# A change to a kernel

A Trainium2 kernel in Tile for eight cores. Each change is traced through the code before it is run; then its result is given, and at the end why.

## The inputs

From the reference program:

~~~python
D_MODEL = 1024
BATCH = 1
SEQ = 512
DEPTH = 2
GRID_W = 64
CTX_LEN = 256
ROPE_THETA = 10000.0
NORM_EPS = 1e-6
SUBLN_EPS = 1e-5
LN_EPS = 1e-5
Q_BLOCK = 128
A_GROUPS = 8
A_WIDTH = D_MODEL // 2
A_GROUP_DIM = A_WIDTH // A_GROUPS
A_CHUNK = 128
B_HEADS = 4
B_HEAD_DIM = 64
B_V_DIM = 2 * B_HEAD_DIM
B_WIDTH = B_HEADS * B_V_DIM
B_QK = B_HEADS * 2 * B_HEAD_DIM
EVEN_IN = 3 * A_WIDTH + 2 * B_QK + 2 * B_WIDTH
EVEN_MIX = A_WIDTH + B_WIDTH
EVEN_SPLITS = (A_WIDTH, 2 * A_WIDTH, 3 * A_WIDTH, 3 * A_WIDTH + B_QK,
               3 * A_WIDTH + 2 * B_QK, 3 * A_WIDTH + 2 * B_QK + B_WIDTH)
C_HEADS = 8
C_NOPE = 128
C_ROPE = 64
C_V = 128
C_Q_RANK = 256
C_KV_RANK = 128
C_WIDTH = C_HEADS * C_V
ODD_IN = C_Q_RANK + C_KV_RANK + C_ROPE + C_WIDTH
ODD_SPLITS = (C_Q_RANK, C_Q_RANK + C_KV_RANK, C_Q_RANK + C_KV_RANK + C_ROPE)
N_EVEN = (DEPTH + 1) // 2
N_ODD = DEPTH // 2
kernel_name = 'hybrid_gmlp_diffattn_mla_prefix_dit'
F32 = jnp.float32
~~~

The reference program's inputs, by name, type and shape, before any split over the cores:

~~~text
x: bfloat16 [1, 512, 1024]
c: bfloat16 [1, 1024]
ctx: bfloat16 [1, 256, 1024]
c_ctx: bfloat16 [1024]
norm_w: bfloat16 [2, 1024]
ada_w: bfloat16 [2, 1024, 3072]
ada_b: bfloat16 [2, 3072]
even_w_in: bfloat16 [1, 1024, 3584]
a_ws: bfloat16 [1, 8, 128, 128]
a_bs: bfloat16 [1, 8, 128]
a_ln_w: bfloat16 [1, 512]
a_ln_b: bfloat16 [1, 512]
b_lq1: bfloat16 [1, 64]
b_lk1: bfloat16 [1, 64]
b_lq2: bfloat16 [1, 64]
b_lk2: bfloat16 [1, 64]
b_subln_w: bfloat16 [1, 128]
even_w_out: bfloat16 [1, 1024, 1024]
odd_w_in: bfloat16 [1, 1024, 1472]
c_q_norm_w: bfloat16 [1, 256]
c_wq_b: bfloat16 [1, 256, 1536]
c_kv_norm_w: bfloat16 [1, 128]
c_wkv_b: bfloat16 [1, 128, 2048]
odd_w_out: bfloat16 [1, 1024, 1024]
final_w: bfloat16 [1024]
~~~

## The kernel

This version passes the check below. Parts that the changes do not touch are left out, as marked.

~~~python
import math
import numpy as np
import concourse.bass as bass
from concourse import mybir
from concourse.libnrt import PhysicalAddress, get_dma_mask_from_physical, logical_to_physical_core_id
BF = mybir.dt.bfloat16
FH = mybir.dt.float16
F32 = mybir.dt.float32
ACT = mybir.ActivationFunctionType
OP = mybir.AluOpType
AX = mybir.AxisListType
GROUPS = [list(range(8))]
CORES = ("core_a", "core_b", "hbm")
PAIRS = ("core_a", "core_b")
P = 128
LAM_INIT = 0.8 - 0.6 * math.exp(-0.3 * 0)
# ... lines 17 to 82 left out
def kernel(tc, ins, outs):
# ... lines 84 to 92 left out
    def after(dma, inst):
        tc.add_manual_dep(dma.ins, inst.ins.name,
                          mybir.DependencyInfo(mybir.DependencyClass.Sync, mybir.DependencyReason.DATA),
                          reason="paced load")
    from contextlib import ExitStack
    with ExitStack() as st:
        sb = st.enter_context(tc.sbuf_pool(name="sb", bufs=1))
        wk = st.enter_context(tc.sbuf_pool(name="wk", bufs=2))
        pbig = st.enter_context(tc.psum_pool(name="pbig", bufs=2))
        pacc = st.enter_context(tc.psum_pool(name="pacc", bufs=2))
        ptr = st.enter_context(tc.psum_pool(name="ptr", bufs=1))
        pts = st.enter_context(tc.psum_pool(name="pts", bufs=1))
        st.enter_context(tc.manual_schedule(engines={E.PE, E.Activation, E.DVE, E.Pool, E.SP}))
        def big(name, shape=(P, 2, 512), dt=F32):
            return pbig.tile(list(shape), dt, name=name, tag="big")
        def acc(name, shape=(P, 512), dt=F32):
            return pacc.tile(list(shape), dt, name=name, tag="acc")
        turn = [0]
        def trp(name, shape, dt=F32):
            n = int(np.prod(shape[1:])) * mybir.dt.size(dt)
            turn[0] ^= 1
            if turn[0] or n > 1536:
                turn[0] = 1
                return ptr.tile(list(shape), dt, name=name, tag="tr")
            return pts.tile(list(shape), dt, name=name, tag="ts")
        dz = sb.tile([P, P], BF, name="dz")
        def warm(n, out):
            for _ in range(n):
                nc.tensor.matmul(out, dz[:], dz[:], start=True, stop=True)
        def tile(name, shape, dt=F32, tag=None):
            return sb.tile(list(shape), dt, name=name, tag=tag or name)
        mm = nc.tensor.matmul
        V, A, G = nc.vector, nc.scalar, nc.gpsimd
# ... lines 126 to 131 left out
        cmat = tile("cmat", [P, 2 * P], FH)
        A.dma_start(out=cmat[:], in_=c_mat[:, 0:2 * P])
        rowsA = tile("rowsA", [22, P], BF)
        A.dma_start(out=rowsA[0:16, :], in_=ins["norm_w"].rearrange("l (b c) -> (l b) c", c=P))
        A.dma_start(out=rowsA[16:22, :], in_=ins["ada_b"].rearrange("l (b c) -> (l b) c", c=P))
        xt = tile("xt", [P, 3, 1024], BF, "xt")
        xl_v = ins["x"][0].rearrange("(f t p) d -> p f t d", f=2, p=P)
        xc_v = ins["ctx"][0].rearrange("(f p) d -> p f d", p=P)
# ... lines 140 to 148 stand in the diff
        W = {}
        def load_seg(nm):
            W[nm] = tile("W_" + nm, [P, 8, P], BF)
            return nc.sync.dma_start(out=W[nm][:], in_=wv[:, :, SRC[nm], bass.ds(hb, 1), :].rearrange("p k h c -> p k (h c)"))
        chalf = tile("chalf", [P, 224])
        cm2 = tile("cm2", [P, 3 * P], FH)
        rowsB = tile("rowsB", [13, P], BF)
        aws = tile("aws", [P, 2, P], BF)
        bs2 = tile("bs2", [2, P], BF)
        lnb = tile("lnb", [P, P], BF)
        lv = tile("lv", [1, 4, 64], BF)
        for i, nm in enumerate(["b_lq1", "b_lk1", "b_lq2", "b_lk2"]):
            G.dma_start(out=lv[:, i, :], in_=ins[nm][:, :])
        mhalf = tile("mhalf", [P, 4])
        G.memset(mhalf[:], -0.5)
        ones = tile("ones", [P, P], BF)
        G.memset(ones[:], 1.0)
        hones = tile("hones", [P, P], BF)
        G.memset(hones[:], 0.5)
        eps6 = tile("eps6", [P, 1])
        G.memset(eps6[:], 1e-6)
        one1 = tile("one1", [1, P])
        G.memset(one1[:], 1.0)
        idh = cmat[:, 0:P]
        roth = cmat[:, P:2 * P]
        sel2 = cm2[0:2, 0:P]
        idb = tile("idb", [P, P], BF)
        G.tensor_copy(idb[:], idh)
        idf = tile("idf", [P, P])
        G.tensor_copy(idf[:], idh)
        def rsqrt_ms(out, ss, n, eps):
            w = ss.shape[-1]
            G.tensor_scalar(out=out, in0=ss, scalar1=1.0 / n, scalar2=eps, op0=OP.mult, op1=OP.add)
            G.tensor_tensor(out=out, in0=out, in1=mhalf[0:ss.shape[0], 0:w], op=OP.pow)
        lp = tile("lp", [1, 2, 64])
        G.dma_start(out=rowsB[0:1, :], in_=ins["b_subln_w"][:, :])
        G.dma_start(out=rowsB[1:2, :], in_=ins["a_ln_w"][:, :])
        G.dma_start(out=rowsB[2:4, :], in_=ins["c_q_norm_w"][0].rearrange("(b c) -> b c", c=P))
        G.dma_start(out=rowsB[4:5, :], in_=ins["c_kv_norm_w"][:, :])
        G.dma_start(out=rowsB[5:13, :], in_=ins["final_w"].rearrange("(b c) -> b c", c=P))
        G.dma_start(out=bs2[:], in_=ins["a_bs"][0])
        condf = tile("condf", [P, 2, 8])
        V.tensor_copy(condf[:], cond[:])
        cth = tile("cth", [P, 2, 8])
        A.activation(out=cth[:], in_=condf[:], func=ACT.Tanh, scale=0.5)
        V.scalar_tensor_tensor(out=condf[:], in0=cth[:], scalar=1.0, in1=condf[:], op0=OP.add, op1=OP.mult)
        sc = tile("sc", [P, 8, 2], FH)
        V.tensor_scalar(out=sc[:], in0=condf[:].rearrange("p c k -> p k c"), scalar1=0.5, scalar2=None, op0=OP.mult)
# ... lines 197 to 202 stand in the diff
        nlam1 = tile("nlam1", [1, 1])
        V.tensor_tensor(out=nlam1[:], in0=le[:, 1:2], in1=le[:, 0:1], op=OP.subtract)
        V.tensor_scalar(out=nlam1[:], in0=nlam1[:], scalar1=-LAM_INIT, scalar2=None, op0=OP.add)
        def ada_mm(w, layer, n=0):
            pmt = trp("pm%d" % layer, (P, 136)) if layer == 0 else acc("pm1", (P, 136))
            pm = pmt[:, 0:6].rearrange("p (a b) -> p a b", a=3)
            warm(n, pmt[:, 8:136])
            for j in range(3):
                for k in range(8):
                    mm(pm[:, j, :], w[:, k, j * P:(j + 1) * P], sc[:, k, :], start=(k == 0), stop=(k == 7))
            return pm
        nlam = tile("nlam", [P, 1])
        def ada_mine(pm, layer):
            mine = tile("mine%d" % layer, [P, 3, 2])
# ... lines 217 to 222 stand in the diff
        V.tensor_copy(vcA[:], vr[:])
        lps = acc("lps", (P, 1))
# ... lines 225 to 255 stand in the diff
        nc.sync.dma_start(out=chalf[:], in_=c_half[bass.ds(half, 1), :, :].rearrange("a p c -> p (a c)"))
        load_seg("q")
        load_seg("av")
        load_seg("au")
# ... lines 260 to 272 stand in the diff
        for i, tb in enumerate([cosT, sinT]):
            G.tensor_tensor(out=tb[:], in0=chalf[:, 72 * i:72 * i + 4].unsqueeze(2).to_broadcast([P, 4, 64]),
                            in1=chalf[:, 72 * i + 8:72 * i + 72].unsqueeze(1).to_broadcast([P, 4, 64]), op=OP.mult)
# ... lines 276 to 284 stand in the diff
        xm = tile("xm", [P, 8, 384], FH)
# ... lines 286 to 291 stand in the diff
        for k in range(8):
            if k < 6:
                A.activation(out=xm[:, k, 256:384], in_=xB[:, k, :], func=ACT.Identity, scale=s0[:, k, 1:2], bias=m0[:, k, 1:2])
# ... lines 295 to 301 stand in the diff
                mm(ps, W[seg][:, k, :], xm[:, k, :], start=(k == 0), stop=(k == 7))
        def rope_rest(seg, ps, dst):
            pre = wk.tile([P, 256], FH, name="pre", tag="pre")
            A.copy(pre[:], ps[:, 0:256])
            A.copy(dst[:, 256:384], ps[:, 256:384])
            t1 = wk.tile([P, 256], F32, name="t1", tag="t1")
            V.tensor_tensor(out=t1[:], in0=ps[:, 0:256], in1=cosF, op=OP.mult)
            pr = acc("pr_" + seg, (P, 256))
            mm(pr[:], roth, pre[:], start=True, stop=True)
            t2 = wk.tile([P, 256], F32, name="t2", tag="t2")
            V.tensor_tensor(out=t2[:], in0=pr[:], in1=sinF, op=OP.mult)
            return V.tensor_tensor(out=dst[:, 0:256], in0=t1[:], in1=t2[:], op=OP.add)
# ... lines 314 to 327 stand in the diff
        for t in range(3):
            for k in range(8):
                mm(ps[:, t, :], xm[:, k, t * P:(t + 1) * P], W["av"][:, k, :], start=(k == 0), stop=(k == 7))
        for t in range(3):
            A.activation(out=gv[:, t, :], in_=ps[:, t, :], func=ACT.Gelu, accum_out=st_[:, 0, t:t + 1])
        for t in range(3):
            j2 = wk.tile([P, P], F32, name="j2", tag="j2")
            V.scalar_tensor_tensor(out=j2[:], in0=gv[:, t, :], scalar=1.0, in1=gv[:, t, :], op0=OP.mult, op1=OP.mult,
                                   accum_out=st_[:, 1, t:t + 1])
# ... lines 337 to 339 left out
        xo_c = ins["ctx"][0].rearrange("(f s j) d -> s f j d", f=2, s=8)
        for f in range(2):
            nc.sync.dma_start(out=xown[48 * f:48 * f + 32, :], in_=xo_l[bass.ds(pid, 1), f, :, :].rearrange("s j d -> (s j) d"))
            nc.sync.dma_start(out=xown[48 * f + 32:48 * f + 48, :], in_=xo_c[bass.ds(pid, 1), f, :, :].rearrange("s j d -> (s j) d"))
        ckr = tile("ckr", [P, 2, 96])
# ... lines 345 to 351 stand in the diff
        sendA = tile("sendA", [P, 8, 48], BF)
        recA = tile("recA", [P, 8, 48], BF)
        recB = tile("recB", [P, 8, 48], BF)
        ev1 = tile("ev1", [P, 8, 3, 2])
# ... lines 356 to 360 left out
        def at_s(t, hfs=(0, 1), ms_=(0, 1)):
            if t not in S0:
                S0[t] = [big("S"), big("S")]
            for m in ms_:
                for hf in hfs:
                    ql = qT[64 * m:64 * m + 64, t * P:(t + 1) * P]
                    lo, hi = (0, 384) if t < 2 else (256, 384)
                    mm(S0[t][m][:, hf, 0:hi - lo], ql, kT[hf][64 * m:64 * m + 64, lo:hi], start=True, stop=True)
        nm8s = {}
        def at_max(t, m):
            n = 384 if t < 2 else 128
            nm = wk.tile([P, 1], F32, name="nm", tag="nm", bufs=4)
            V.reduce_max(out=nm[:], in_=S0[t][m][:, :, 0:n], axis=AX.XY, negate=True)
            nm8 = wk.tile([P, 1], F32, name="nm8", tag="nm8", bufs=4)
            V.tensor_scalar(out=nm8[:], in0=nm[:], scalar1=0.125, scalar2=None, op0=OP.mult)
            nm8s[t, m] = nm8
        def at_exp(t, m):
            n = 384 if t < 2 else 128
            if m == 0:
                sm[t] = wk.tile([P, 2], F32, name="sm", tag="sm")
            e = wk.tile([P, 2, 384], BF, name="e%d" % m, tag="e%d" % m)
            A.activation(out=e[:, :, 0:n], in_=S0[t][m][:, :, 0:n], func=ACT.Exp, scale=0.125, bias=nm8s[t, m][:],
                         accum_out=sm[t][:, m:m + 1])
            es[t, m] = e
        D0 = {}
        def at_diag(t):
            rc = wk.tile([P, 2], F32, name="rc", tag="rc")
            V.reciprocal(rc[:], sm[t][:])
            D = wk.tile([P, 2, P], BF, name="D", tag="D")
            V.tensor_scalar(out=D[:, 0, :], in0=idb[:], scalar1=rc[:, 0:1], scalar2=None, op0=OP.mult)
            V.tensor_scalar(out=D[:, 1, :], in0=idb[:], scalar1=rc[:, 1:2], scalar2=nlam[:], op0=OP.mult, op1=OP.mult)
            D0[t] = D
        pTs = {}
        def at_tr(t):
            pTs[t] = wk.tile([P, 2, 3, P], BF, name="pT", tag="pT")
            hn = 3 if t < 2 else 1
            for hf in range(2):
                tp = acc("pTp", (P, 3, P))
                for i in range(hn):
                    for m in range(2):
                        mm(tp[:, i, :], es[t, m][:, hf, i * P:(i + 1) * P], D0[t][:, m, :], start=(m == 0), stop=(m == 1))
                A.copy(pTs[t][:, hf, 0:hn, :], tp[:, 0:hn, :])
        def at_o(t):
            O = trp("O", (P, P))
            n = 3 if t < 2 else 1
            for hf in range(2):
                for i in range(n):
                    mm(O[:], pTs[t][:, hf, i, :], Vt[hf][:, i if t < 2 else 2, :], start=(hf == 0 and i == 0), stop=(hf == 1 and i == n - 1))
            Ot[t] = O
        post = {}
        def at_post(t, hold=None):
            if hold is not False:
                O = Ot[t]
                so = wk.tile([P, 1], F32, name="so", tag="so")
                j2 = wk.tile([P, P], F32, name="j2", tag="j2")
                A.activation(out=j2[:], in_=O[:], func=ACT.Square, accum_out=so[:])
                ro = wk.tile([P, 1], F32, name="ro", tag="ro")
                rsqrt_ms(ro[:], so[:], 128.0, 1e-5)
                post[t] = (O, ro)
                if hold:
                    return None
            O, ro = post[t]
            on = wk.tile([P, P], FH, name="on", tag="on")
            V.tensor_scalar(out=on[:], in0=O[:], scalar1=ro[:], scalar2=None, op0=OP.mult)
            op_ = acc("onT", (P, P), FH)
            nc.tensor.transpose(op_[:], on[:], idh)
            return V.scalar_tensor_tensor(out=send_cols(sendB, t), in0=tok_cols(op_[:], t), scalar=wsub[:],
                                          in1=tok_cols(zg[:, t * P:(t + 1) * P], t), op0=OP.mult, op1=OP.mult)
        def pair_send(cc, sem, dst, src):
            for arm in tc.SwitchCoreId([E.Pool], n=256):
                rank = arm.logical % 8
                pa = PhysicalAddress.from_phys(logical_to_physical_core_id(arm.logical - rank + (rank ^ 1), arm.node_id_4), node_id=arm.node_id_4)
                cc.remote_dma(dst, src, remote_sem=sem, pid=pa.pnc, routing_id=pa.rid,
                              dma_engine_mask=get_dma_mask_from_physical(arm.pa.phys, pa.phys))
        with tc.collective(replica_groups=GROUPS, shared_outs=[kT[1][:], Vt[1][:], stall[:]], sems=3) as cc:
            rk, rv, r = cc.sems
            pair_send(cc, rk, kT[1][:], kT[0][:])
            at_s(0, hfs=(0,))
            ps_au = trp("ps_au", (P, 384))
            proj(ps_au[:], "au")
            gu = tile("gu", [P, 384])
            A.activation(out=gu[:], in_=ps_au[:], func=ACT.Gelu)
            A.preload_act_table_set("exp_and_others")
            inc = cc.remote_dma_broadcast_einops(stall[:], st_[:].rearrange("p a b -> p (a b)"), remote_sem=r, repeat="R p f -> S p R f")
            cc.wait_inc(rk, 16, acquire=[kT[1][:]])
# ... lines 446 to 548 stand in the diff
            xoT = tile("xoT", [P, 8, 96], BF)
            A.copy(xoT[:], xop[:])
            A.preload_act_table_set("natural_log_exp_and_others")
            def expand(name, src, dt=F32, eng=G):
                t = tile(name, [P, 8, 2, 48], dt)
                for f in range(2):
# ... lines 555 to 569 stand in the diff
        nc.sync.dma_start(out=wq[:], in_=ins["c_wq_b"][0].rearrange("(k p) c -> p k c", p=P))
        W1z = tile("W1z", [P, 8, 1024], BF)
# ... lines 572 to 591 stand in the diff
        ms = pts.tile([P, 96], F32, name="ms", tag="ts")
# ... lines 593 to 599 stand in the diff
        for k in range(8):
            down(k, t1h[:, k, :], k == 0, False)
        for q in range(4):
            sl = slice(2 * q, 2 * q + 2)
            V.tensor_tensor(out=h1[:, sl, :], in0=Hq[q][:], in1=g0e[:, sl, :], op=OP.mult)
            (G if q < 2 else V).tensor_tensor(out=h1[:, sl, :], in0=h1[:, sl, :], in1=xoT[:, sl, :], op=OP.add)
            A.activation(out=hsq[:, sl, :], in_=h1[:, sl, :], func=ACT.Square)
            for bb in (2 * q, 2 * q + 1):
                mm(ms[:], ones[:], hsq[:, bb, :], start=(bb == 0), stop=(bb == 7))
        tab = tile("tab", [P, 4, 2, 2, 32])
        for f in range(2):
            for u in range(2):
                G.tensor_tensor(out=tab[:, :, u, f, :], in0=chalf[:, 144 + 4 * f:148 + 4 * f].unsqueeze(2).to_broadcast([P, 4, 32]),
                                in1=chalf[:, 152 + 32 * u:184 + 32 * u].unsqueeze(1).to_broadcast([P, 4, 32]), op=OP.mult)
        wqr = tile("wqr", [P, 2, P], BF)
        G.tensor_copy(wqr[:, :, 0:64], wq[:, :, 128:192])
        wsrc = wq[:, :, 128:192].rearrange("p k (s a b) -> p k s a b", s=2, a=2)
        wdst = wqr[:, :, 64:128].rearrange("p k (s a b) -> p k s a b", s=2, a=2)
        for a in range(2):
            G.tensor_copy(wdst[:, :, :, a, :], wsrc[:, :, :, 1 - a, :])
        for q in range(2):
            V.tensor_tensor(out=h1s[:, 4 * q:4 * q + 4, :], in0=h1[:, 4 * q:4 * q + 4, :], in1=s1e[:, 4 * q:4 * q + 4, :], op=OP.mult)
        lnv = tile("lnv", [P, 96])
        A.activation(out=lnv[:], in_=ms[:], func=ACT.Ln, scale=1.0 / 1024, bias=eps6[:])
        rs = tile("rs", [P, 96])
        A.activation(out=rs[:], in_=lnv[:], func=ACT.Exp, scale=-0.5)
# ... lines 626 to 632 left out
        A.activation(out=dsq[:], in_=dn[:, 0:3, :], func=ACT.Square)
# ... lines 634 to 643 left out
        A.activation(out=lnd[:], in_=msd[:], func=ACT.Ln, scale=1.0 / 128, bias=eps6[:])
        rd = tile("rd", [P, 2, 96])
        A.activation(out=rd[:], in_=lnd[:], func=ACT.Exp, scale=-0.5)
# ... lines 647 to 649 left out
        V.tensor_tensor(out=k1t[:], in0=krp[:], in1=ckr[:], op=OP.mult)
        V.tensor_tensor(out=skv[:, 1, :], in0=k1t[:, 0, :], in1=k1t[:, 1, :], op=OP.add)
        V.scalar_tensor_tensor(out=skv[:, 0, :], in0=dn[:, 0, :], scalar=vcB[:, 4:5], in1=rd[:, 0, :], op0=OP.mult, op1=OP.mult)
        for k in range(2):
            gate_q = V.scalar_tensor_tensor(out=sq[:, k, :, :], in0=dn[:, 1 + k, :].rearrange("p (f j) -> p f j", f=2)[:, :, 0:32],
                                            scalar=vcB[:, 2 + k:3 + k], in1=rd[:, 1, :].rearrange("p (f j) -> p f j", f=2)[:, :, 0:32],
                                            op0=OP.mult, op1=OP.mult)
        A.preload_act_table_set("exp_and_others")
        Wo1 = tile("Wo1", [P, 8, 1024], BF, "xt")
        wo1v = ins["odd_w_out"][0].rearrange("(k p) c -> p k c", p=P)
        for i in range(4):
            d = nc.sync.dma_start(out=Wo1[:, 2 * i:2 * i + 2, :], in_=wo1v[:, 2 * i:2 * i + 2, :])
            if i == 0:
                after(d, gate_q)
        KV = tile("KV", [P, 2, 8, 96], FH)
        CQ = tile("CQ", [P, 2, 8, 64], FH)
        with tc.collective(replica_groups=GROUPS, shared_outs=[KV[:], CQ[:]], sems=2) as cc:
            ra, rb = cc.sems
            inc = cc.remote_dma_broadcast_einops(KV[:], skv[:], remote_sem=ra, repeat="R p a c -> S p a R c")
            inc2 = cc.remote_dma_broadcast_einops(CQ[:], sq[:].rearrange("p a f j -> p a (f j)"), remote_sem=rb, repeat="R p a c -> S p a R c")
            cc.wait_inc(ra, inc, acquire=[KV[:]])
            cc.wait_inc(rb, inc2, acquire=[CQ[:]])
# ... lines 672 to 688 stand in the diff
        kn = tile("kn", [P, 2, 384], FH)
        kp = big("kp")
        for j in range(2):
            mm(kp[:, j, 0:384], wkv[:, 0:P], ckvT[:, 384 * j:384 * j + 384], start=True, stop=True)
        A.copy(kn[:, 0, :], kp[:, 0, 0:384])
# ... lines 694 to 707 stand in the diff
        rO = tile("rO", [P, 8, 64], BF)
        S1, e1, sm1 = {}, {}, {}
        def l1_s(t):
            S1[t] = big("S1")
            for j in range(2):
                mm(S1[t][:, j, 0:384], qn[:, t * P:(t + 1) * P], kn[:, j, :], start=True, stop=False)
                mm(S1[t][:, j, 0:384], qr[:, t * P:(t + 1) * P], krT[:, 384 * j:384 * j + 384], start=False, stop=True)
        nm1 = {}
        def l1_max(t):
            nm = wk.tile([P, 1], F32, name="nm", tag="nm", bufs=4)
            V.reduce_max(out=nm[:], in_=S1[t][:, :, 0:384], axis=AX.XY, negate=True)
            nm8 = wk.tile([P, 1], F32, name="nm8", tag="nm8", bufs=4)
            V.tensor_scalar(out=nm8[:], in0=nm[:], scalar1=isq, scalar2=None, op0=OP.mult)
            nm1[t] = nm8
        def l1_exp(t):
            e = wk.tile([P, 2, 384], BF, name="e0", tag="e0")
            sm1[t] = wk.tile([P, 1], F32, name="sm1", tag="sm1")
            A.activation(out=e[:], in_=S1[t][:, :, 0:384], func=ACT.Exp, scale=isq, bias=nm1[t][:], accum_out=sm1[t][:])
            e1[t] = e
        D1, p1 = {}, {}
        def l1_diag(t):
            rc = wk.tile([P, 1], F32, name="rc1", tag="rc1")
            V.reciprocal(rc[:], sm1[t][:])
            D1[t] = wk.tile([P, P], FH, name="D1", tag="D1")
            V.tensor_scalar(out=D1[t][:], in0=idh, scalar1=rc[:], scalar2=None, op0=OP.mult)
        tps = {}
        def l1_tr(t):
            for hf in range(2):
                tps[hf] = acc("pTp", (P, 3, P))
                for i in range(3):
                    mm(tps[hf][:, i, :], e1[t][:, hf, i * P:(i + 1) * P], D1[t][:], start=True, stop=True)
        def l1_ev(t):
            p1[t] = wk.tile([P, 2, 3, P], BF, name="pT", tag="pT")
            A.copy(p1[t][:, 0], tps[0][:])
            V.tensor_copy(p1[t][:, 1], tps[1][:])
        def l1_o(t):
            O = trp("O1", (P, P))
            for j in range(6):
                mm(O[:], V1[:, j, :], p1[t][:, j // 3, j % 3, :], start=(j == 0), stop=(j == 5))
            A.copy(sO[:, 2 * t:2 * t + 2, :].rearrange("p s j -> p (s j)"), O[:])
# ... lines 748 to 755 stand in the diff
            for j in range(3):
# ... lines 757 to 764 stand in the diff
        l1_max(2)
        l1_s(3)
        l1_ev(0)
        l1_exp(2)
        l1_o(0)
# ... lines 770 to 786 stand in the diff
            (r,) = cc.sems
            inc = cc.remote_dma_broadcast_einops(rO[:], sO[:], remote_sem=r, rearrange="R p S f -> S p R f")
            H2 = [acc("H2a", (P, 4, 64)), acc("H2b", (P, 4, 64))]
            warm(24, H2[0][:].rearrange("p a b -> p (a b)")[:, 0:P])
            cc.wait_inc(r, inc, acquire=[rO[:]])
        og = tile("og", [P, 8, 64], BF)
        for q in range(2):
            V.scalar_tensor_tensor(out=og[:, 4 * q:4 * q + 4, :], in0=rO[:, 4 * q:4 * q + 4, :], scalar=0.5,
                                   in1=zs[:, 4 * q:4 * q + 4, :], op0=OP.mult, op1=OP.mult)
# ... lines 796 to 799 left out
        ss2p = pts.tile([64, 1], F32, name="ss2p", tag="ts")
        fT = [big("fT0", (P, 4, P)), big("fT1", (P, 4, P))]
        for b in range(8):
            for i in range(8):
                mm(H2[b // 4][:, b % 4, :], Wo1[:, i, b * P:(b + 1) * P], og[:, i, :], start=(i == 0), stop=(i == 7))
        for q in range(2):
            sl = slice(4 * q, 4 * q + 4)
            V.tensor_tensor(out=h2[:, sl, :], in0=H2[q][:], in1=m1[:, 16 + 4 * q:20 + 4 * q, 0:1].to_broadcast([P, 4, 64]), op=OP.mult)
# ... lines 808 to 816 left out
        A.activation(out=ln2[:], in_=ss2p[:], func=ACT.Ln, scale=1.0 / 1024, bias=eps6[0:64, :])
        r2 = tile("r2", [64, 1])
        A.activation(out=r2[:], in_=ln2[:], func=ACT.Exp, scale=-0.5)
        A.activation(out=fo[:, 0:512], in_=fT[0][0:64, :, :].rearrange("p a b -> p (a b)"), func=ACT.Copy, scale=r2[:])
        V.tensor_scalar(out=fo[:, 512:1024], in0=fT[1][0:64, :, :].rearrange("p a b -> p (a b)"), scalar1=r2[:], scalar2=None, op0=OP.mult)
        ov = outs[0][0].rearrange("(f s j) d -> f j s d", f=2, s=8)
        with tc.collective(replica_groups=GROUPS, shared_outs=[fall[:]], sems=1) as cc:
            (r,) = cc.sems
# ... lines 825 to 827 left out
            for arm in tc.SwitchCoreId([E.Pool], n=256):
                rank = arm.logical % 8
                pa = PhysicalAddress.from_phys(logical_to_physical_core_id(arm.logical - rank, arm.node_id_4), node_id=arm.node_id_4)
                if rank:
                    cc.remote_dma(fall[:, rank, :], fo[:], remote_sem=r, pid=pa.pnc, routing_id=pa.rid,
                                  dma_engine_mask=get_dma_mask_from_physical(arm.pa.phys, pa.phys))
                else:
                    cc.wait_entry_barrier(synchronizes=[fall[:]])
                    cc.wait_inc(r, total, acquire=[fall[:]])
# ... lines 837 to 840 left out
~~~

## The check

Each version is built for the chip and then run in the instruction-level simulator with its race detector on. The run must end, and the outputs must be finite and agree with the reference within bounds. A version can fail by a data race, a semaphore race, a deadlock, NaN or inf, wrong values, a read of memory that it has not written, or a refusal by the build. The simulator fills memory that was never written with NaN and refuses most reads of bytes that still belong to an earlier tile. Tile gives a tile its slot at its first write; tiles of one tag take their slots in the order in which the code first writes them, while other ready work may be reordered; a deadlock over slots is found when the kernel is built. The race detector takes semaphore waits and drains, with what follows from them, as order. Queue order serves between TensorE's matmuls and transposes, except in the row-tile case below; on another engine it does not order a compute instruction's write after an earlier compute instruction's read, whatever the distance. It also counts as data races, when nothing orders them, two engines on one PSUM bank and 32-partition quadrant, reads included; two matmuls from different row tiles of one tiling mode into one bank and quadrant; and two Pool instructions in which different Q7 cores both read or both write the same 16 partitions, the cores being counted from each operand's start partition. A wait on an engine's compute instruction covers its earlier compute instructions. Most reads of SBUF or PSUM bytes last written under another tensor's name are refused, padding included.

## Change 1, to the kernel above

~~~diff
--- before.py
+++ after.py
@@ -140,9 +140,9 @@
         def load_x(t):
             nc.sync.dma_start(out=xt[:, t:t + 1, :], in_=xl_v[:, bass.ds(half, 1), t:t + 1, :].rearrange("p f t d -> p (f t) d"))
         load_x(0)
+        load_x(1)
         ada0 = tile("ada0", [P, 8, 384], BF)
         nc.sync.dma_start(out=ada0[:], in_=aw[0].rearrange("(p k) c -> p k c", k=8))
-        load_x(1)
         nc.sync.dma_start(out=xt[:, 2:3, :], in_=xc_v[:, bass.ds(half, 1), :])
         wv = ins["even_w_in"][0].rearrange("(k p) (s h c) -> p k s h c", p=P, s=7, h=4)
         SRC = {"au": 0, "av": 1, "az": 2, "q": 3, "k": 4, "bv": 5, "bz": 6}
@@ -197,6 +197,25 @@
         V.tensor_tensor(out=lp[:], in0=lv[:, 0:4:2, :], in1=lv[:, 1:4:2, :], op=OP.mult)
         ls = tile("ls", [1, 2])
         V.reduce_sum(out=ls[:], in_=lp[:], axis=AX.X)
+        ss0 = tile("ss0", [P, 3])
+        r0 = tile("r0", [P, 3])
+        xh = {}
+        xA = big("xA", (P, 2, 8, P), FH)
+        xB = acc("xB", (P, 8, P), FH)
+        xp = {0: xA[:, 0], 1: xA[:, 1], 2: xB[:]}
+        def x_sq(t):
+            junk = wk.tile([P, 1024], BF, name="junk", tag="junk")
+            A.activation(out=junk[:], in_=xt[:, t, :], func=ACT.Square, accum_out=ss0[:, t:t + 1])
+        def x_h(t):
+            xh[t] = wk.tile([P, 1024], FH, name="xh", tag="xh", bufs=3)
+            V.tensor_scalar(out=xh[t][:], in0=xt[:, t, :], scalar1=r0[:, t:t + 1], scalar2=None, op0=OP.mult)
+        def x_tr(t):
+            for k in range(8):
+                nc.tensor.transpose(xp[t][:, k, :], xh[t][:, k * P:(k + 1) * P], idh)
+        x_sq(0)
+        rsqrt_ms(r0[:, 0:1], ss0[:, 0:1], 1024.0, 1e-6)
+        x_sq(1)
+        rsqrt_ms(r0[:, 1:2], ss0[:, 1:2], 1024.0, 1e-6)
         le = tile("le", [1, 2])
         A.activation(out=le[:], in_=ls[:], func=ACT.Exp)
         A.preload_act_table_set("gelu_and_others")
@@ -217,6 +236,8 @@
             i = V.tensor_tensor(out=mine[:], in0=pm,
                                 in1=vcA[:, 16 + 3 * layer:19 + 3 * layer].unsqueeze(2).to_broadcast([P, 3, 2]), op=OP.add)
             return mine, i
+        wt = trp("wt", (P, P))
+        warm(44, wt[:])
         vr = trp("vrA", (P, 22), BF)
         nc.tensor.transpose(vr[:], rowsA[:], idb[0:22, 0:22])
         vcA = tile("vcA", [P, 22])
@@ -225,31 +246,20 @@
         mm(lps[:], one1[:], nlam1[:], start=True, stop=True)
         V.tensor_copy(nlam[:], lps[:])
         ev0 = tile("ev0", [P, 8, 3, 2])
-        ss0 = tile("ss0", [P, 3])
-        r0 = tile("r0", [P, 3])
-        xh = {}
-        xA = big("xA", (P, 2, 8, P), FH)
-        xB = acc("xB", (P, 8, P), FH)
-        xp = {0: xA[:, 0], 1: xA[:, 1], 2: xB[:]}
-        def x_sq(t):
-            junk = wk.tile([P, 1024], BF, name="junk", tag="junk")
-            if t == 2:
-                V.scalar_tensor_tensor(out=junk[:], in0=xt[:, t, :], scalar=1.0, in1=xt[:, t, :], op0=OP.mult, op1=OP.mult,
-                                       accum_out=ss0[:, t:t + 1])
-            else:
-                A.activation(out=junk[:], in_=xt[:, t, :], func=ACT.Square, accum_out=ss0[:, t:t + 1])
-        def x_h(t):
-            xh[t] = wk.tile([P, 1024], FH, name="xh", tag="xh", bufs=3)
-            V.tensor_scalar(out=xh[t][:], in0=xt[:, t, :], scalar1=r0[:, t:t + 1], scalar2=None, op0=OP.mult)
-        def x_tr(t):
-            for k in range(8):
-                nc.tensor.transpose(xp[t][:, k, :], xh[t][:, k * P:(k + 1) * P], idh)
-        x_sq(0)
-        rsqrt_ms(r0[:, 0:1], ss0[:, 0:1], 1024.0, 1e-6)
+        kps = trp("ps_k", (P, 384))
         x_h(0)
+        x_h(1)
         x_tr(0)
-        kps = trp("ps_k", (P, 384))
+        x_tr(1)
         pm0 = ada_mm(ada0, 0)
+        vr = trp("vrB", (P, 13), BF)
+        nc.tensor.transpose(vr[:], rowsB[:], idb[0:13, 0:13])
+        vcB = tile("vcB", [P, 13])
+        V.tensor_copy(vcB[:], vr[:])
+        wsub = tile("wsub", [P, 1])
+        G.tensor_scalar(out=wsub[:], in0=vcB[:, 0:1], scalar1=0.5 * (1.0 - LAM_INIT), scalar2=None, op0=OP.mult)
+        wln = tile("wln", [P, 1])
+        G.tensor_scalar(out=wln[:], in0=vcB[:, 1:2], scalar1=0.5, scalar2=None, op0=OP.mult)
         mine0, gate0 = ada_mine(pm0, 0)
         d = load_seg("k")
         after(d, gate0)
@@ -260,13 +270,11 @@
         nc.sync.dma_start(out=cm2[:], in_=c_mat[:, 2 * P:5 * P])
         nc.sync.dma_start(out=aws[:], in_=ins["a_ws"][0].rearrange("g p q -> p g q"))
         nc.sync.dma_start(out=lnb[:], in_=ins["a_ln_b"][:, :].to_broadcast([P, P]))
-        x_sq(1)
         x_sq(2)
         with tc.collective(replica_groups=GROUPS, shared_outs=[ev0[:]], sems=1) as cc:
             (r,) = cc.sems
             inc = cc.remote_dma_broadcast_einops(ev0[:], mine0[:], remote_sem=r, repeat="R p j c -> S p R j c")
-            for t in (1, 2):
-                rsqrt_ms(r0[:, t:t + 1], ss0[:, t:t + 1], 1024.0, 1e-6)
+            rsqrt_ms(r0[:, 2:3], ss0[:, 2:3], 1024.0, 1e-6)
             cc.wait_inc(r, inc, acquire=[ev0[:]])
         cosT = tile("cosT", [P, 4, 64])
         sinT = tile("sinT", [P, 4, 64])
@@ -276,9 +284,8 @@
         m0 = ev0[:].rearrange("p r j c -> p (r j) c")
         cosF = cosT[:].rearrange("p a b -> p (a b)")
         sinF = sinT[:].rearrange("p a b -> p (a b)")
-        for t in (1, 2):
-            x_h(t)
-            x_tr(t)
+        x_h(2)
+        x_tr(2)
         s0 = tile("s0", [P, 8, 2])
         V.scalar_tensor_tensor(out=s0[:], in0=m0[:, 8:16, :], scalar=1.0,
                                in1=vcA[:, 0:8].unsqueeze(2).to_broadcast([P, 8, 2]), op0=OP.add, op1=OP.mult)
@@ -286,6 +293,7 @@
         kT = [tile("kT0", [P, 384], FH), tile("kT1", [P, 384], FH)]
         qT = tile("qT", [P, 384], FH)
         dk = acc("dk", (P, P))
+        warm(14, dk[:])
         for k in range(8):
             V.tensor_scalar(out=xm[:, k, 0:256].rearrange("p (a b) -> p a b", a=2), in0=xA[:, :, k, :],
                             scalar1=s0[:, k, 0:1], scalar2=m0[:, k, 0:1], op0=OP.mult, op1=OP.add)
@@ -295,7 +303,6 @@
             else:
                 V.tensor_scalar(out=xm[:, k, 256:384], in0=xB[:, k, :], scalar1=s0[:, k, 1:2], scalar2=m0[:, k, 1:2],
                                 op0=OP.mult, op1=OP.add)
-            warm(2, dk[:])
             mm(kps[:], W["k"][:, k, :], xm[:, k, :], start=(k == 0), stop=(k == 7))
         def proj(ps, seg):
             for k in range(8):
@@ -314,14 +321,19 @@
         gate_k = rope_rest("k", kps, kT[0][:])
         d = load_seg("bv")
         after(d, gate_k)
+        load_seg("az")
+        load_seg("bz")
         ada1 = tile("ada1", [P, 8, 384], BF)
         for i in range(2):
             nc.sync.dma_start(out=ada1[:, 4 * i:4 * i + 4, :], in_=aw[1].rearrange("(p k) c -> p k c", k=8)[:, 4 * i:4 * i + 4, :])
-        load_seg("az")
-        load_seg("bz")
         qps = trp("ps_q", (P, 384))
         proj(qps[:], "q")
         rope_rest("q", qps, qT[:])
+        wsT = tile("wsT", [P, 2, P], BF)
+        tp = acc("wstp", (P, 2, P), BF)
+        for g in range(2):
+            nc.tensor.transpose(tp[:, g, :], aws[:, g, :], idb[:])
+        V.tensor_copy(wsT[:], tp[:])
         gv = tile("gv", [P, 3, P])
         st_ = tile("st_", [P, 2, 3])
         ps = acc("ps_av", (P, 3, P))
@@ -345,7 +357,7 @@
         nc.sync.dma_start(out=ckr[:].rearrange("p a b -> p (a b)"), in_=c_kr[bass.ds(pid, 1), :, :].rearrange("s p c -> p (s c)"))
         Wo = tile("Wo", [P, 8, 1024], BF, "Wo")
         wov = ins["even_w_out"][0].rearrange("(k p) c -> p k c", p=P)
-        for i in range(3):
+        for i in range(4):
             nc.sync.dma_start(out=Wo[:, 2 * i:2 * i + 2, :], in_=wov[:, 2 * i:2 * i + 2, :])
         Vt = [tile("Vt0", [P, 3, P], FH), tile("Vt1", [P, 3, P], FH)]
         sendB = tile("sendB", [P, 8, 48], BF)
@@ -446,103 +458,94 @@
             at_s(0, hfs=(1,))
             at_max(0, 0)
             at_exp(0, 0)
-            at_max(0, 1)
-            at_exp(0, 1)
             ps_v = trp("ps_v", (P, 3, P))
             for t in range(3):
                 for k in range(8):
                     mm(ps_v[:, t, :], xm[:, k, t * P:(t + 1) * P], W["bv"][:, k, :], start=(k == 0), stop=(k == 7))
+            at_max(0, 1)
             V.tensor_copy(Vt[0][:], ps_v[:])
+            at_exp(0, 1)
             pair_send(cc, rv, Vt[1][:], Vt[0][:])
-            at_s(1)
-            vr = trp("vrB", (P, 13), BF)
-            nc.tensor.transpose(vr[:], rowsB[:], idb[0:13, 0:13])
-            wsT = tile("wsT", [P, 2, P], BF)
-            tp = acc("wstp", (P, 2, P), BF)
-            for g in range(2):
-                nc.tensor.transpose(tp[:, g, :], aws[:, g, :], idb[:])
-            vcB = tile("vcB", [P, 13])
-            V.tensor_copy(vcB[:], vr[:])
-            V.tensor_copy(wsT[:], tp[:])
+            at_s(1, ms_=(0,))
+            at_max(1, 0)
+            ps_az = trp("ps_az", (P, 384))
+            proj(ps_az[:], "az")
+            at_s(1, ms_=(1,))
             at_diag(0)
+            at_exp(1, 0)
+            at_tr(0)
+            at_max(1, 1)
+            tz = wk.tile([P, 384], F32, name="tz", tag="tz")
+            A.activation(out=tz[:], in_=ps_az[:], func=ACT.Tanh, scale=0.5)
+            at_exp(1, 1)
+            uz = tile("uz", [P, 384])
+            V.scalar_tensor_tensor(out=uz[:], in0=tz[:], scalar=1.0, in1=ps_az[:], op0=OP.add, op1=OP.mult)
+            G.tensor_tensor(out=uz[:], in0=uz[:], in1=gu[:], op=OP.mult)
+            ps_bz = trp("ps_bz", (P, 384))
+            proj(ps_bz[:], "bz")
             cc.wait_inc(r, inc, acquire=[stall[:]])
             cc.wait_inc(rv, 16, acquire=[Vt[1][:]])
-        at_tr(0)
-        at_max(1, 0)
-        at_exp(1, 0)
-        at_max(1, 1)
-        at_exp(1, 1)
-        ps = trp("ps_az", (P, 384))
-        proj(ps[:], "az")
+        at_s(2, ms_=(0,))
+        at_max(2, 0)
+        at_o(0)
+        at_s(2, ms_=(1,))
+        at_diag(1)
+        at_tr(1)
+        at_max(2, 1)
         tz = wk.tile([P, 384], F32, name="tz", tag="tz")
-        A.activation(out=tz[:], in_=ps[:], func=ACT.Tanh, scale=0.5)
-        uz = tile("uz", [P, 384])
-        V.scalar_tensor_tensor(out=uz[:], in0=tz[:], scalar=1.0, in1=ps[:], op0=OP.add, op1=OP.mult)
-        G.tensor_tensor(out=uz[:], in0=uz[:], in1=gu[:], op=OP.mult)
-        at_s(2)
-        at_o(0)
-        at_diag(1)
-        wsub = tile("wsub", [P, 1])
-        G.tensor_scalar(out=wsub[:], in0=vcB[:, 0:1], scalar1=0.5 * (1.0 - LAM_INIT), scalar2=None, op0=OP.mult)
-        wln = tile("wln", [P, 1])
-        G.tensor_scalar(out=wln[:], in0=vcB[:, 1:2], scalar1=0.5, scalar2=None, op0=OP.mult)
+        A.activation(out=tz[:], in_=ps_bz[:], func=ACT.Tanh, scale=0.5)
+        at_exp(2, 0)
+        at_exp(2, 1)
+        zg = tile("zg", [P, 384])
+        V.scalar_tensor_tensor(out=zg[:], in0=tz[:], scalar=1.0, in1=ps_bz[:], op0=OP.add, op1=OP.mult)
+        at_post(0, hold=True)
         smk = tile("smk", [P, 8, 6])
         G.tensor_tensor(out=smk[:], in0=stall[:], in1=chalf[:, 216:224].unsqueeze(2).to_broadcast([P, 8, 6]), op=OP.mult)
         ssum = tile("ssum", [P, 6])
         V.reduce_sum(out=ssum[:], in_=smk[:].rearrange("p r s -> p s r"), axis=AX.X)
         mom = tile("mom", [P, 2, 3])
         V.tensor_scalar(out=mom[:].rearrange("p a b -> p (a b)"), in0=ssum[:], scalar1=1.0 / 512, scalar2=None, op0=OP.mult)
+        at_diag(2)
         var = tile("var", [P, 3])
         V.tensor_tensor(out=var[:], in0=mom[:, 0, :], in1=mom[:, 0, :], op=OP.mult)
         V.tensor_tensor(out=var[:], in0=mom[:, 1, :], in1=var[:], op=OP.subtract)
         V.tensor_scalar(out=var[:], in0=var[:], scalar1=0.0, scalar2=None, op0=OP.max)
         rln = tile("rln", [P, 3])
         rsqrt_ms(rln[:], var[:], 1.0, 1e-5)
-        at_tr(1)
-        at_max(2, 0)
-        at_exp(2, 0)
-        at_max(2, 1)
-        at_exp(2, 1)
-        pm1 = ada_mm(ada1, 1)
-        mine1, _ = ada_mine(pm1, 1)
-        ps = trp("ps_bz", (P, 384))
-        proj(ps[:], "bz")
-        tz = wk.tile([P, 384], F32, name="tz", tag="tz")
-        A.activation(out=tz[:], in_=ps[:], func=ACT.Tanh, scale=0.5)
-        zg = tile("zg", [P, 384])
-        V.scalar_tensor_tensor(out=zg[:], in0=tz[:], scalar=1.0, in1=ps[:], op0=OP.add, op1=OP.mult)
+        at_post(0, hold=False)
+        at_o(1)
+        at_post(1, hold=True)
+        at_tr(2)
+        vn = tile("vn", [P, 3, P], FH)
+        for t in range(3):
+            V.tensor_scalar(out=vn[:, t, :], in0=gv[:, t, :], scalar1=mom[:, 0, t:t + 1], scalar2=rln[:, t:t + 1],
+                            op0=OP.subtract, op1=OP.mult)
+        cps = trp("cps", (P, P))
+        for g in range(2):
+            mm(cps[64 * g:64 * g + 64, :], lnb[:, 64 * g:64 * g + 64], wsT[:, g, :], start=True, stop=False)
+            mm(cps[64 * g:64 * g + 64, :], sel2[:, 64 * g:64 * g + 64], bs2[:], start=False, stop=True)
+        Cm = tile("Cm", [P, P])
+        A.activation(out=Cm[:], in_=cps[:], func=ACT.Copy, scale=0.5)
         with tc.collective(replica_groups=GROUPS, shared_outs=[recA[:], recB[:], ev1[:]], sems=3) as cc:
             ra, rb, rm = cc.sems
-            im = cc.remote_dma_broadcast_einops(ev1[:], mine1[:], remote_sem=rm, repeat="R p j c -> S p R j c")
-            at_diag(2)
-            at_post(0)
-            at_o(1)
-            vn = tile("vn", [P, 3, P], FH)
-            for t in range(3):
-                G.tensor_scalar(out=vn[:, t, :], in0=gv[:, t, :], scalar1=mom[:, 0, t:t + 1], scalar2=rln[:, t:t + 1],
-                                op0=OP.subtract, op1=OP.mult)
-            at_tr(2)
-            cps = acc("cps", (P, P))
-            for g in range(2):
-                mm(cps[64 * g:64 * g + 64, :], lnb[:, 64 * g:64 * g + 64], wsT[:, g, :], start=True, stop=False)
-                mm(cps[64 * g:64 * g + 64, :], sel2[:, 64 * g:64 * g + 64], bs2[:], start=False, stop=True)
-            Cm = tile("Cm", [P, P])
-            A.activation(out=Cm[:], in_=cps[:], func=ACT.Copy, scale=0.5)
-            at_post(1)
             at_o(2)
+            at_post(2, hold=True)
             mx = acc("mx", (P, 3, P))
             for g in range(2):
                 for t in range(3):
                     mm(mx[64 * g:64 * g + 64, t, :], vn[:, t, 64 * g:64 * g + 64], wsT[:, g, :], start=True, stop=True)
+            at_post(1, hold=False)
             ta = tile("ta", [P, 3, P])
             V.scalar_tensor_tensor(out=ta[:], in0=mx[:], scalar=wln[:], in1=Cm[:].unsqueeze(1).to_broadcast([P, 3, P]),
                                    op0=OP.mult, op1=OP.add)
-            at_post(2, hold=True)
+            gate_b = at_post(2, hold=False)
             for t in range(3):
                 gate_a = V.tensor_tensor(out=send_cols(sendA, t), in0=tok_cols(ta[:, t, :], t), in1=tok_cols(uz[:, t * P:(t + 1) * P], t), op=OP.mult)
+            ib = cc.remote_dma_broadcast_einops(recB[:], sendB[:], remote_sem=rb, rearrange="R p S f -> S p R f")
             ia = cc.remote_dma_broadcast_einops(recA[:], sendA[:], remote_sem=ra, rearrange="R p S f -> S p R f")
-            gate_b = at_post(2, hold=False)
-            ib = cc.remote_dma_broadcast_einops(recB[:], sendB[:], remote_sem=rb, rearrange="R p S f -> S p R f")
+            pm1 = ada_mm(ada1, 1)
+            mine1, _ = ada_mine(pm1, 1)
+            im = cc.remote_dma_broadcast_einops(ev1[:], mine1[:], remote_sem=rm, repeat="R p j c -> S p R j c")
             xop = trp("xop", (P, 8, 96), BF)
             for k in range(8):
                 nc.tensor.transpose(xop[:, k, :], xown[:, k * P:(k + 1) * P], idb[0:96, 0:96])
@@ -555,15 +558,14 @@
                     eng.tensor_copy(t[:, :, f, 0:32], src[:, :, 0:1].to_broadcast([P, 8, 32]))
                     eng.tensor_copy(t[:, :, f, 32:48], src[:, :, 1:2].to_broadcast([P, 8, 16]))
                 return t[:].rearrange("p k f j -> p k (f j)")
+            g0e = expand("g0e", m0[:, 16:24, :], eng=V)
+            cc.wait_inc(rb, ib, acquire=[recB[:]])
+            cc.wait_inc(ra, ia, acquire=[recA[:]])
             cc.wait_inc(rm, im, acquire=[ev1[:]])
-            g0e = expand("g0e", m0[:, 16:24, :], eng=V)
-            cc.wait_inc(ra, ia, acquire=[recA[:]])
-            cc.wait_inc(rb, ib, acquire=[recB[:]])
-        d = nc.sync.dma_start(out=Wo[:, 6:8, :], in_=wov[:, 6:8, :])
-        after(d, gate_b)
         W1 = tile("W1", [P, 8, 448], BF)
         w1v = ins["odd_w_in"][0].rearrange("(k p) c -> p k c", p=P)
-        nc.sync.dma_start(out=W1[:], in_=w1v[:, :, 0:448])
+        d = nc.sync.dma_start(out=W1[:], in_=w1v[:, :, 0:448])
+        after(d, gate_a)
         wkv = tile("wkv", [P, 256], BF)
         nc.sync.dma_start(out=wkv[:], in_=ins["c_wkv_b"][0])
         wq = tile("wq", [P, 2, 192], BF)
@@ -572,20 +574,15 @@
         for i in range(3):
             nc.sync.dma_start(out=W1z[:, 3 * i:min(8, 3 * i + 3), :], in_=w1v[:, 3 * i:min(8, 3 * i + 3), 448:1472])
         m1 = ev1[:].rearrange("p r j c -> p (r j) c")
-        s1 = tile("s1", [P, 8, 2])
-        V.scalar_tensor_tensor(out=s1[:], in0=m1[:, 8:16, :], scalar=1.0,
-                               in1=vcA[:, 8:16].unsqueeze(2).to_broadcast([P, 8, 2]), op0=OP.add, op1=OP.mult)
-        s1e = expand("s1e", s1[:], eng=V)
-        t1h = expand("t1h", m1[:, 0:8, :], FH, eng=V)
         Hq = [acc("H0", (P, 2, 96)), acc("H1", (P, 2, 96)), big("H2", (P, 2, 96)), big("H3", (P, 2, 96))]
         rA = recA[:].rearrange("p (h f) j -> p h (f j)", f=2)
         rB = recB[:].rearrange("p (h f) j -> p h (f j)", f=2)
+        warm(20, Hq[3][:].rearrange("p a b -> p (a b)")[:, 0:P])
         for b in range(8):
             for h in range(4):
-                mm(Hq[b // 2][:, b % 2, :], Wo[:, h, b * P:(b + 1) * P], rA[:, h, :], start=(b % 2 == 0 and h == 0), stop=False,
+                mm(Hq[b // 2][:, b % 2, :], Wo[:, 4 + h, b * P:(b + 1) * P], rB[:, h, :], start=(b % 2 == 0 and h == 0), stop=False,
                    skip_group_check=True)
         dn = ptr.tile([P, 4, 96], F32, name="dn", tag="tr")
-        warm(24, dn[:].rearrange("p a b -> p (a b)")[:, 0:P])
         h1 = tile("h1", [P, 8, 96])
         h1s = tile("h1s", [P, 8, 96])
         hsq = tile("hsq", [P, 8, 96], BF)
@@ -593,7 +590,12 @@
         for q in range(4):
             for b in (2 * q, 2 * q + 1):
                 for h in range(4):
-                    mm(Hq[q][:, b % 2, :], Wo[:, 4 + h, b * P:(b + 1) * P], rB[:, h, :], start=False, stop=(h == 3), skip_group_check=True)
+                    mm(Hq[q][:, b % 2, :], Wo[:, h, b * P:(b + 1) * P], rA[:, h, :], start=False, stop=(h == 3), skip_group_check=True)
+        s1 = tile("s1", [P, 8, 2])
+        V.scalar_tensor_tensor(out=s1[:], in0=m1[:, 8:16, :], scalar=1.0,
+                               in1=vcA[:, 8:16].unsqueeze(2).to_broadcast([P, 8, 2]), op0=OP.add, op1=OP.mult)
+        s1e = expand("s1e", s1[:], eng=V)
+        t1h = expand("t1h", m1[:, 0:8, :], FH, eng=V)
         def down(k, mv, first, last):
             for i, (w, n) in enumerate([(W1[:, k, 256:384], P), (W1[:, k, 0:128], P), (W1[:, k, 128:256], P), (W1[:, k, 320:448], P)]):
                 mm(dn[0:n, i, :], w, mv, start=(first and i == 0), stop=last, skip_group_check=True)
@@ -672,17 +674,19 @@
         x1z = tile("x1z", [P, 8, 2, 32], FH)
         V.tensor_tensor(out=x1z[:], in0=x1[:].rearrange("p k (f j) -> p k f j", f=2)[:, :, :, 0:32],
                         in1=t1h.rearrange("p k (f j) -> p k f j", f=2)[:, :, :, 0:32], op=OP.add)
-        Z = [big("Za", (P, 4, 64)), big("Zb", (P, 4, 64))]
-        for b in range(8):
-            for k in range(8):
-                mm(Z[b // 4][:, b % 4, :], W1z[:, k, b * P:(b + 1) * P], x1z[:, k].rearrange("p f j -> p (f j)"), start=(k == 0), stop=(k == 7))
         zs = tile("zs", [P, 8, 64], BF)
-        for q in range(2):
+        def z_part(q, pool_tile):
+            for b in range(4):
+                for k in range(8):
+                    mm(pool_tile[:, b, :], W1z[:, k, (4 * q + b) * P:(4 * q + b + 1) * P], x1z[:, k].rearrange("p f j -> p (f j)"),
+                       start=(k == 0), stop=(k == 7))
+            return pool_tile
+        def z_gate(q, z):
             tz1 = wk.tile([P, 4, 64], F32, name="tz1", tag="tz1")
-            A.activation(out=tz1[:], in_=Z[q][:], func=ACT.Tanh, scale=0.5)
-            V.scalar_tensor_tensor(out=zs[:, 4 * q:4 * q + 4, :], in0=tz1[:], scalar=1.0, in1=Z[q][:], op0=OP.add, op1=OP.mult)
-        fall = tile("fall", [64, 8, 1024], BF, "Wo")
-        G.memset(fall[:], 0.0)
+            A.activation(out=tz1[:], in_=z[:], func=ACT.Tanh, scale=0.5)
+            V.scalar_tensor_tensor(out=zs[:, 4 * q:4 * q + 4, :], in0=tz1[:], scalar=1.0, in1=z[:], op0=OP.add, op1=OP.mult)
+        z0 = z_part(0, trp("Za", (P, 4, 64)))
+        z_gate(0, z0)
         ckvT = KV[:, 0, :, :].rearrange("p r c -> p (r c)")
         krT = KV[:, 1, :, :].rearrange("p r c -> p (r c)")
         cqT = [CQ[:, k, :, :].rearrange("p r c -> p (r c)") for k in range(2)]
@@ -694,14 +698,16 @@
         V.tensor_copy(kn[:, 1, :], kp[:, 1, 0:384])
         qn = tile("qn", [P, 512], FH)
         qr = tile("qr", [P, 512], FH)
-        ps = acc("ps_qn")
+        tabf = tab[:].rearrange("p s u f j -> p (s u f j)")
+        pq = acc("ps_qn")
         for k in range(2):
-            mm(ps[:], wq[:, k, 0:P], cqT[k], start=(k == 0), stop=(k == 1))
-        A.copy(qn[:], ps[:])
-        ps = acc("ps_qr")
+            mm(pq[:], wq[:, k, 0:P], cqT[k], start=(k == 0), stop=(k == 1))
+        pr = acc("ps_qr")
         for k in range(2):
-            mm(ps[:], wqr[:, k, :], cqT[k], start=(k == 0), stop=(k == 1))
-        V.tensor_tensor(out=qr[:], in0=ps[:], in1=tab[:].rearrange("p s u f j -> p (s u f j)"), op=OP.mult)
+            mm(pr[:], wqr[:, k, :], cqT[k], start=(k == 0), stop=(k == 1))
+        for lo, hi in [(0, P), (P, 512)]:
+            A.copy(qn[:, lo:hi], pq[:, lo:hi])
+            V.tensor_tensor(out=qr[:, lo:hi], in0=pr[:, lo:hi], in1=tabf[:, lo:hi], op=OP.mult)
         isq = (128 + 64) ** -0.5
         V1 = tile("V1", [P, 6, P], BF)
         sO = tile("sO", [P, 8, 64], BF)
@@ -748,8 +754,8 @@
         fall = tile("fall", [64, 8, 1024], BF, "Wo")
         G.memset(fall[:], 0.0)
         l1_s(0)
+        l1_max(0)
         l1_s(1)
-        l1_max(0)
         l1_exp(0)
         vp = [acc("vp", (P, 3, P)), acc("vp", (P, 3, P))]
         for q in range(2):
@@ -757,8 +763,8 @@
                 mm(vp[q][:, j, :], ckvT[:, (3 * q + j) * P:(3 * q + j + 1) * P], wkv[:, P:2 * P], start=True, stop=True)
         l1_max(1)
         A.copy(V1[:, 0:3, :], vp[0][:])
+        A.copy(V1[:, 3:6, :], vp[1][:])
         l1_exp(1)
-        V.tensor_copy(V1[:, 3:6, :], vp[1][:])
         l1_s(2)
         l1_diag(0)
         l1_tr(0)
@@ -770,17 +776,19 @@
         l1_diag(1)
         l1_tr(1)
         l1_max(3)
+        z1 = z_part(1, trp("Zb", (P, 4, 64)))
         l1_ev(1)
         l1_exp(3)
+        l1_diag(2)
         l1_o(1)
-        l1_diag(2)
         l1_tr(2)
+        l1_diag(3)
         l1_ev(2)
+        l1_tr(3)
         l1_o(2)
-        l1_diag(3)
-        l1_tr(3)
         l1_ev(3)
         l1_o(3)
+        z_gate(1, z1)
         A.preload_act_table_set("natural_log_exp_and_others")
         fo = tile("fo", [64, 1024], BF)
         with tc.collective(replica_groups=GROUPS, shared_outs=[rO[:]], sems=1) as cc:
~~~

### Trace

1. Hunks in order.
- Loads: `load_x(1)` moves before ada0.
- `x_sq(0)`, `x_sq(1)` and their `rsqrt_ms` move up; `x_sq(2)` moves to ACT.
- `wt` adds a `trp` tile.
- kps, x_h/x_tr(0,1), pm0 and vrB are regrouped; wsub and wln move up.
- Collective 0 keeps only the rsqrt for t=2; dk is warmed once by 14 matmuls.
- az/bz load before ada1; wstp moves up; Wo loads four parts at once.
- The layer-0 attention order, the collective sends and the waits are rearranged; `cps` moves from acc to trp.
- W1 is gated by gate_a; Hq takes rB first; `warm(20, Hq[3]...)` replaces the warm on dn.
- Z moves from big to two `trp` tiles, with `z_gate(1, z1)` after `l1_o(3)`; the earlier `fall` goes away.
- qn/qr are split into column ranges; the l1 order is changed.

2. Pools. big is 2 slots of 2 banks, acc is 2 of one bank, and tr and ts have one slot of one bank each: 8 banks. `trp` flips `turn[0]`; 1 gives tr, 0 gives ts, and only n > 1536 forces tr. All five engines are under `tc.manual_schedule`.

3. Early trp sequence: wt tr, vrA ts, ps_k tr, pm0 ts, vrB tr, ps_q ts. Does vrB collide with ps_k? The slot comes at first write: vrB's transpose precedes `mm(kps[:], ...)`, and vrB's last reader is `V.tensor_copy(vcB[:], vr[:])`, also earlier. The order wt, vrB, kps frees each slot in time. rowsB is filled by Pool-queue DMAs written well before the transpose.

4. x_sq. xt[:,1] is loaded by the moved `load_x(1)` before the Square; ss0 and r0 are written column by column before x_h reads them. junk has 2 slots, and its third use follows the first on ACT. xA is 4096 bytes: t=0 fills one bank and t=1 the other. xB in acc follows lps, whose reader is the nlam copy. All close.

5. First attention collective. ps_au tr, ps_v ts, ps_az tr, ps_bz ts: ps_au's reader gu precedes ps_az, and ps_v's copy to Vt[0] precedes ps_bz. S(1,0) takes S(0,0)'s slot after `at_exp(0, 0)`; S(1,1) takes S(0,1)'s after `at_exp(0, 1)`; S(2,0) and S(2,1) follow `at_exp(1, 0)` and `at_exp(1, 1)`. e, D, sm and pT each reuse a slot (t=2 over t=0) after their t=0 reader. kT[1] is acquired before `at_s(0,hfs=(1,))`, Vt[1] before `at_o(0)`.

6. O tiles: O(0) tr (ps_az's last reader, uz, is earlier), O(1) ts (after zg), cps tr (after `at_post(0, hold=False)`), O(2) ts. O(1) is still to be read by `at_post(1, hold=False)`, which stands after `at_o(2)`. Is this a cycle? PE's first matmul of O(2) needs V's `on` for t=1. V's stream ahead of it is the rln work, post(0), vn and then `on`; it needs ro(1) from Pool and ACT's Square of O(1), both before O(2)'s work, and V has nothing between that reads O(2). PE waits and V proceeds, so the chain ends without a loop.

7. acc in that region: mx, then onT(1), then onT(2), then pm1. V reads onT(1) and mx (in `ta`) before it computes `on` for t=2, so onT(2) finds a slot free. Sends go rb, ra, rm with three separate semaphores, each awaited once with its acquire.

8. Hq. Warming Hq[3] sets bits in columns 0 to 127. At b=6, h=0 `start=True` clears the bits over the whole bank, as the Trainium skill's PSUM page states for `first_mm`. b=7 then overwrites columns 96 to 191 where bits are clear. Wo rows 4+h still pair with rB and h with rA. dn without its warm begins with a start over all 128 partitions, so blocks 1 to 3 overwrite too. m1 is read after ev1's acquire. Values agree.

9. Layer 1 trp calls. Let X be the pool of Za. All sizes are at most 1024 bytes, so the flip is strict whatever the unprinted start parity: Za X, O1(0) Y, Zb X, O1(1) Y, O1(2) X, O1(3) Y. Printed lines between hold no other trp; vp, kp, pq, pr and pTp come from acc or big. Za is finished by `z_gate(0, z0)`, so Zb gets X. O1(1) follows `A.copy(sO[...], O[:])` of O1(0).

10. Does O1(2) get X? Zb's last readers are in `z_gate(1, z1)`: `A.activation(out=tz1[:], in_=z[:], func=ACT.Tanh, ...)` and the V product. The code runs `l1_o(2)`, `l1_ev(3)`, `l1_o(3)`, `z_gate(1, z1)`. O1(2)'s first matmul on PE must wait for Zb to be released, hence for that Tanh. ACT in order holds `A.copy(sO[:, 4:6, ...], O[:])` of `l1_o(2)`, then `l1_ev(3)`'s copy, `l1_o(3)`'s copy, then Tanh. The first copy needs PE's O1(2). So PE waits for ACT's Tanh, which sits behind an ACT copy waiting for PE. Unlike step 6, the releasing reader is behind a consumer of the new tile on the same engine. The loop could open only if Tanh were hoisted past those copies, which manual scheduling of E.Activation does not suggest.

11. Remaining places. qn/qr ranges [0,128) and [128,512) cover 512 columns. pTp slots: `l1_ev(2)` precedes `l1_tr(3)`. `fall` is still created and zeroed before `l1_s(0)`, after Wo's last matmul.

12. Ranking: the single-slot cycle of step 10 exists on any parity and is met while building, before any data is produced. Step 6 is a milder cross-engine wait that resolves. The forecast is a slot deadlock on Zb against O1(2); the residual doubt is whether ACT's Tanh may be moved ahead.

Verdict before the run: it deadlocks (chance of passing: 8 in 100).

### Result

The version deadlocked.

~~~text
concourse.bass_interp.DeadlockException: Deadlock detected!
Tile O1_1802 (needed by I-1803, InstMatmult from kernel.py::752) is waiting for a slot of tag 'ts' of pool 'pts' (bufs=1); all of that tag's slots are held by Zb_1728.
If the tiles on a line above must be live at the same time, raise bufs= for their tag or give some of them another tag.
Core 0, ins I-1804, InstMatmult from kernel.py::752 deadlocked waiting for instruction I-1803, InstMatmult from kernel.py::752 to start in instruction I-1804
Core 0, ins I-1805, InstMatmult from kernel.py::752 deadlocked waiting for instruction I-1804, InstMatmult from kernel.py::752 to start in instruction I-1805
Core 0, ins I-1809, InstTensorCopy from kernel.py::753 deadlocked waiting for instruction I-1808, InstMatmult from kernel.py::752 to complete in instruction I-1809
Core 0, ins I-1811, InstTensorCopy from kernel.py::747 deadlocked waiting for instruction I-1809, InstTensorCopy from kernel.py::753 to start in instruction I-1811
Core 0, ins I-1814, InstMatmult from kernel.py::752 deadlocked waiting for instruction I-1811, InstTensorCopy from kernel.py::747 to complete in instruction I-1814
Core 0, ins I-1815, InstMatmult from kernel.py::752 deadlocked waiting for instruction I-1811, InstTensorCopy 
~~~

## Trying a fix

Step 10 found this fault: `O1_1802`, written at 752, needs the single `ts` slot held by `Zb_1728`; the copy I-1809 (753) waits for O1(2), and `z_gate(1, z1)` stands behind it. Both of that gate's reads must be issued before `l1_o(2)`.

~~~diff
--- before.py
+++ after.py
@@ -786,8 +786,8 @@
         l1_ev(2)
         l1_tr(3)
+        z_gate(1, z1)
         l1_o(2)
         l1_ev(3)
         l1_o(3)
-        z_gate(1, z1)
         A.preload_act_table_set("natural_log_exp_and_others")
         fo = tile("fo", [64, 1024], BF)
~~~

Zb's matmuls precede the gate on PE, and its Tanh and product now precede every reader of O1(2), so `ts` comes free. O1(3) takes `tr` after O1(1)'s copy. The gate adds no tile, and its Tanh still precedes the `natural_log_exp_and_others` preload. `ss2p` later takes `ts` after O1(2). The other rotations recount cleanly; the residual risk is a race or value fault elsewhere in the large change that the deadlock hid. Chance of passing: 85 in 100.

The patched version passed the check.

The pass confirms that reading Zb before `l1_o(2)` clears the slot wait, and the check finds no second fault behind it; it was not run on a chip. The patch cures the fault. It gives up the gate's place after `l1_o(3)`, so O1(2)'s first matmul now waits for the gate. The cause's "must be issued before `l1_o(2)`" is too strong: `trp("Zb", (P, 4, 64))` could instead be given a slot apart from the O1 tiles.

## Why change 1 failed

The section on the check gives the deciding rule: tiles of one tag are first written in code order. With one slot, and with the engines held to the written order by `tc.manual_schedule` as here, no reader of the earlier tile may therefore stand, on its engine, behind an instruction that waits, directly or through other engines, for the later tile's first write.

Before the change both Z tiles lay in `big`, and both gates were issued before the attention. The O1 tiles then shared `trp` with no long-lived tile between them, and each was read by its own copy.

On a chip. The build stops while the instructions are being ordered, so no program exists and nothing reaches a chip.

The trace in hindsight. Step 10 decided it, on the alternation of step 9, which holds on recount. Step 9 left the parity open; the message fixes it, since `Zb_1728` holds `ts`, so Za had `ts` too. The printed calls agree, `xop` being the last of them before Za and taking `tr`, but lines left out stand between the two. The doubt about hoisting the Tanh in steps 10 and 12 is settled by the deadlock. Step 6's milder wait of O(2) on O(1) stands unchanged in the patched version, whose pass settles that it resolves.

To carry over. When a change puts a long-lived tile into an alternating single-slot helper such as `trp` in a kernel under `tc.manual_schedule`, list the tag of each later call and check that no reader of the long-lived tile is queued, on its engine, behind anything that waits, directly or through other engines, for the first write of the next tile of that tag.
